# A change to a kernel

A Trainium2 kernel in raw Bass. Each change is traced through the code before it is run; then its result is given, and at the end why.

## The inputs

From the reference program:

~~~python
D_MODEL = 1024
BATCH = 1
SEQ = 1024
DEPTH = 1
GRID_W = 64
HEAD_DIM = 64
RW_HEADS = 4
RW_WIDTH = RW_HEADS * HEAD_DIM
RW_DECAY_RANK = 32
RW_ICLR_RANK = 32
RW_GATE_RANK = 64
RW_GN_EPS = 64e-5
NA_HEADS = 4
NA_WIDTH = NA_HEADS * HEAD_DIM
NA_WIN_ROWS = 8
NA_WIN_COLS = 16
MLA_HEADS = 8
MLA_Q_RANK = 256
MLA_KV_RANK = 128
MLA_NOPE_DIM = 64
MLA_ROPE_DIM = 32
MLA_V_DIM = 64
MLA_WIDTH = MLA_HEADS * MLA_V_DIM
ROPE_THETA = 10000.0
Q_BLOCK = 128
MIX_WIDTH = RW_WIDTH + NA_WIDTH + MLA_WIDTH
RW_IN = 3 * RW_WIDTH + 2 * RW_DECAY_RANK + 2 * RW_ICLR_RANK + RW_GATE_RANK
NA_IN = 3 * NA_WIDTH
MLA_IN = MLA_Q_RANK + MLA_KV_RANK + MLA_ROPE_DIM
IN_WIDTH = RW_IN + NA_IN + MLA_IN
D_FF = -(-8 * D_MODEL // (3 * 256)) * 256
DN_ALPHA = (2 * DEPTH) ** 0.25
DN_BETA = (8 * DEPTH) ** -0.25
LN_EPS = 1e-5
RMS_EPS = 1e-6
NEG_INF = -1e30
kernel_name = "hybrid_rwkv7_natten2d_mla_encoder"
~~~

The reference program's inputs, by name, type and shape:

~~~text
x: float32 [1, 1024, 1024]
ln_in_g: float32 [1024]
ln_in_b: float32 [1024]
w_in: float32 [1, 1024, 2144]
rw_mu: float32 [1, 2, 960]
rw_w0: float32 [1, 2, 256]
rw_w2: float32 [1, 2, 32, 256]
rw_a0: float32 [1, 2, 256]
rw_a2: float32 [1, 2, 32, 256]
rw_g2: float32 [1, 64, 256]
rw_k_k: float32 [1, 256]
rw_k_a: float32 [1, 256]
rw_r_k: float32 [1, 4, 64]
rw_gn_g: float32 [1, 256]
rw_gn_b: float32 [1, 256]
na_rpb: float32 [1, 4, 15, 31]
mla_q_norm_g: float32 [1, 256]
mla_w_q_b: float32 [1, 256, 768]
mla_kv_norm_g: float32 [1, 128]
mla_w_kv_b: float32 [1, 128, 1024]
w_out: float32 [1, 1024, 1024]
ln1_g: float32 [1, 1024]
ln1_b: float32 [1, 1024]
w_ffn_gate: float32 [1, 1024, 2816]
w_ffn_up: float32 [1, 1024, 2816]
w_ffn_down: float32 [1, 2816, 1024]
ln2_g: float32 [1, 1024]
ln2_b: float32 [1, 1024]
~~~

## The kernel

This version passes the check below. Parts that the changes do not touch are left out, as marked.

~~~python
from contextlib import ExitStack
import concourse.bass as bass
from concourse import mybir
F32 = mybir.dt.float32
F32R = mybir.dt.float32r
ALU = mybir.AluOpType
ACT = mybir.ActivationFunctionType
AX = mybir.AxisListType
ds = bass.ds
P = 128
T = 1024
D = 1024
NT = T // P
KT = D // P
HALF = 512
NH = T // HALF
D_FF = 2816
FT = D_FF // P
LN_EPS, RMS_EPS, GN_EPS = 1e-5, 1e-6, 64e-5
ALPHA = 2 ** 0.25
DECAY_SCALE = 0.6065306597126334
M_R, M_K, M_V, M_LORA, M_GATE, M_NQ, M_NK, M_CQ, M_CKV = 0, 2, 4, 6, 7, 8, 10, 12, 14
NM = 15
NSHIFT = 8
PW = T + 2
LEVELS = 7
C_ID, C_HEADS, C_ONES, C_REC_F, C_REC_B, C_BEFORE_F, C_BEFORE_B, C_LV = 0, 1, 2, 3, 4, 5, 6, 7
# ... lines 28 to 30 left out
PARAMS = {}
def _params():
    at = 0
    for name, n in (("ln_in_g", 8), ("ln_in_b", 8), ("mu0", 8), ("mu1", 8), ("w0", 4), ("a0", 4),
                    ("k_k", 2), ("k_a", 2), ("r_k", 2), ("gn_g", 2), ("gn_b", 2), ("qn_g", 2),
                    ("kvn_g", 1), ("ln1_g", 8), ("ln1_b", 8)):
        PARAMS[name] = (at, n)
# ... lines 38 to 43 stand in the diff
    for d in range(2):
        jobs += [(f"A{d}", "act"), (f"N{d}", "dve"), (f"KA{d}", "dve"), (f"R{d}", "dve"), (f"KR{d}", "dve")]
        jobs += [(f"tok{d}{hp}", "act") for hp in range(2)] + [(f"V{d}", "act")]
    jobs += [(f"AV{d}", "act") for d in range(2)]
# ... lines 48 to 64 left out
class Chain:
    def __init__(self, eng, sem):
        self.eng, self.sem, self.base, self.n = eng, sem, 0, 0
    def add(self, ins):
        ins.then_inc(self.sem, 1)
        self.n += 1
    def wait(self):
        self.eng.wait_ge(self.sem, self.base + self.n)
# ... lines 73 to 75 left out
    def leave(self, times):
        assert self.n == self.each, (self.n, self.each)
        self.base, self.n = self.start + times * self.each, 0
def hybrid_encoder(nc, a, out):
    with ExitStack() as ctx:
        def sb(name, cols, dt=F32):
            return ctx.enter_context(nc.sbuf_tensor(name, [P, cols], dt))
        def sem(name):
            return ctx.enter_context(nc.semaphore(name))
        resid_dram = nc.dram_tensor("resid_spill", (P, NT * D), F32, kind="Internal").ap()
# ... lines 86 to 100 stand in the diff
            at, n = PARAMS[name]
            assert i < n
            return par[rows, at + i:at + i + 1]
        ident = cst(C_ID)
        resid = reg(X0, 8192).rearrange("p (t c) -> p t c", t=NT)
        mix = reg(MIX0, 8192).rearrange("p (m t) -> p m t", m=8)
        hT = reg(HT0, 8192).rearrange("p (k t) -> p k t", k=KT)
        proj = reg(PR0, NM * PW).rearrange("p (m t) -> p m t", m=NM)
# ... lines 109 to 123 left out
        def window(row):
            first = min(max(row - 4, 0), 8)
# ... lines 126 to 139 left out
        MLA_SCALE = 96 ** -0.5
        def tok(m):
            return proj[:, m, 1:1 + T]
        def halves(ap):
            return ap.rearrange("p (h c) -> p h c", h=NH)
# ... lines 145 to 147 left out
        At, Rt, Bt, Kt = (prod[:, j] for j in range(4))
        gate_o = reg(PR0 + 16384, 2048).rearrange("p (h t) -> p h t", h=2)
        bonus = reg(PR0 + 18432, 2048).rearrange("p (h t) -> p h t", h=2)
# ... lines 151 to 158 left out
        y_out = mix[:, 0:2]
# ... lines 160 to 162 left out
        at = [ST0, ST0 + 10240]
        free = [(X0, 4096), (X0 + 6144, 2048)]
# ... lines 165 to 187 left out
                lst.append(x)
            Alev.append(four[7:9])
            AVs.append(small(256).rearrange("p (h c) -> p h c", h=2))
        def chunk(tile, d, i):
# ... lines 192 to 207 stand in the diff
        bn = stats[:, 0:NT * 12].rearrange("p (t s) -> p t s", t=NT)
        mv = stats[:, 96:96 + 2 * NT].rearrange("p (t s) -> p t s", t=NT)
        sd = stats[:, 112:120]
        rs = stats[:, 120:128]
# ... lines 212 to 247 left out
        def taken(eng, i, name, before=False):
            who = JOBS[JOB[name]][1]
            eng.wait_ge(OUT[who], i * EACH[who] + NTH[name] + (0 if before else EACH[who]))
        def computed(eng, i, name, before=False):
            eng.wait_ge(job_done, i * NJ + JOB[name] + 1 + (0 if before else NJ))
# ... lines 253 to 264 stand in the diff
        block = ctx.enter_context(nc.Block())
        @block.sync
        def _(sp):
            for t in range(NT):
                sp.dma_start(resid[:, t, :], a["x"][t]).then_inc(x_in[t], 16)
                if t == 3:
                    sp.dma_start(consts[:, :], a["consts"]).then_inc(const_in, 16)
            with sp.Fori(0, NM // NSLOT) as i:
                for s in range(NSLOT):
                    sp.wait_ge(proj_done, i * NSLOT + (s + 1))
                    sp.dma_start(w_ring[s], a["w_in"][i * NSLOT + s]).then_inc(w_in_ready[s], 16)
            sp.wait_ge(spilled, 16)
            sp.dma_start(wv_sb, a["w_nv"]).then_inc(wv_in, 16)
            sp.wait_ge(vproj_done, 4)
            sp.dma_start(na_bias, a["rpb"]).then_inc(bias_in, 16)
            sp.dma_start(rope_sb, a["rope"]).then_inc(rope_in, 16)
            for b in range(2):
                sp.dma_start(w_q[b], a["w_q"][b]).then_inc(w_head[b], 16)
                sp.dma_start(w_kv[b], a["w_kv"][b]).then_inc(w_head[b], 16)
            def head_loads(i, b, weights):
                sp.wait_ge(mt_copied, 2 * i + (b + 1))
                sp.dma_start(qT[b][96:97, :], max_row[0:NT, b, :]).then_inc(max_in[b], 16)
                if weights:
                    sp.wait_ge(pr_v, 2 * i + (b + 1))
                    sp.dma_start(w_q[b], a["w_q"][2 * i + (b + 2)]).then_inc(w_head[b], 16)
                    sp.dma_start(w_kv[b], a["w_kv"][2 * i + (b + 2)]).then_inc(w_head[b], 16)
            with sp.Fori(0, HEADS // 2 - 1) as i:
                for b in range(2):
                    head_loads(i, b, True)
            for b in range(2):
                head_loads(HEADS // 2 - 1, b, False)
# ... lines 296 to 328 stand in the diff
            pool.dma_start(par[:, :], a["params"]).then_inc(par_in, 16)
            pool.dma_start(g_row, a["rows"][0:1, :].partition_broadcast(P)).then_inc(rows_in, 16)
            pool.dma_start(b_row, a["rows"][1:2, :].partition_broadcast(P)).then_inc(rows_in, 16)
            pool.memset(proj[:, 0:NSHIFT, 0:1], 0.0).then_inc(pads, 1)
            pool.memset(proj[:, 0:NSHIFT, T + 1:T + 2], 0.0).then_inc(pads, 1)
            pool.wait_ge(rows_in, 32)
            for t in range(NT):
                pool.wait_ge(ln_tr, 8 * (t // 4 + 1))
                own.add(pool.tensor_tensor(resid[:, t, :], resid[:, t, :], g_row, ALU.mult))
                own.wait()
                pool.tensor_tensor(resid[:, t, :], resid[:, t, :], b_row, ALU.add).then_inc(resid_ready, 1)
            pool.wait_ge(resid_ready, NT)
            pool.dma_start(resid_dram, reg(X0, 8192)).then_inc(spilled, 16)
# ... lines 342 to 344 left out
            pool.wait_ge(evac_a, NM + NSLOT)
            pool.wait_ge(evac_v, NM + NSLOT)
            for n in range(NU):
# ... lines 348 to 350 left out
                for e in range(2):
                    rows = slice(64 * e, 64 * e + 64)
                    pool.tensor_copy(q_diag[rows, n % 2, 64 * e:64 * e + 64],
                                     proj[rows, M_NQ + hp, 1 + 64 * row:1 + 64 * row + 64]).then_inc(q_diag_ready, 1)
# ... lines 355 to 375 left out
            with pool.Fori(0, NT) as i:
# ... lines 377 to 384 left out
                for q in range(4):
                    d, hp = q // 2, q % 2
                    for e in range(2):
                        rows = slice(64 * e, 64 * e + 64)
# ... lines 389 to 413 left out
        def _(act):
# ... lines 415 to 419 left out
            for hf in range(2):
                for k in range(0, KT, 2):
                    act.wait_ge(ln_tr, 8 * hf + k + 1)
                    act.activation(hT[:, k, hf * HALF:(hf + 1) * HALF], bank(k), ACT.Identity,
                                   bias=pcol("ln_in_b", k), scale=pcol("ln_in_g", k)).then_inc(ln_evac_a, 1)
# ... lines 425 to 477 left out
            def head_exps(i, b, ahead, ahead2):
                for kt in range(NT):
# ... lines 480 to 482 left out
                    act.activation(halves(e_ring[(kt) % NE]), psum[:, 2 * (kt % 2):2 * (kt % 2) + 2, :], ACT.Exp,
                                   scale=MLA_SCALE).then_inc(e_ready, 1)
# ... lines 485 to 501 left out
            for j in range(8):
                act.wait_ge(z_done, j + 1)
                b = 2 * (j % 2) + 4
                act.activation(halves((Rt if j < 4 else Kt)[:, j % 4]), psum[:, b:b + 2, :], ACT.Sigmoid,
                               bias=pcol("w0" if j < 4 else "a0", j % 4)).then_inc(z_sig, 1)
# ... lines 507 to 512 left out
            for q in range(4):
# ... lines 514 to 517 left out
                act.activation(gfac[:, q], y1[b].rearrange("p (c t) -> p c t", t=P)[:, :, P - 1], ACT.Exp,
                               scale=-DECAY_SCALE).then_inc(ex_ready, 1)
                if q < 2:
                    act.activation(At[:, q], y0[b], ACT.Exp, scale=-DECAY_SCALE).then_inc(ex_ready, 1)
                    act.activation(Rt[:, q], y1[b], ACT.Exp, scale=-DECAY_SCALE).then_inc(ex_ready, 1)
                    act.activation(ex[b], y1[b], ACT.Exp, scale=DECAY_SCALE).then_inc(ex_ready, 1)
                else:
                    act.activation(At[:, q], y1[b], ACT.Exp, scale=DECAY_SCALE).then_inc(ex_ready, 1)
                    act.activation(ex[b], y0[b], ACT.Exp, scale=-DECAY_SCALE).then_inc(ex_ready, 1)
            act.sem_inc(out_a, EACH["act"])
            with act.Fori(0, NT) as i:
                for name, who in JOBS:
# ... lines 530 to 549 left out
                    else:
                        d = int(name[-1])
                        dst = AVs[d] if kind == "AV" else Us[d]
                        if kind == "AV":
                            taken(act, i, f"AZ{d}", before=True)
                        for e in range(2):
                            ins = act.activation(dst[:, :, 64 * e:64 * e + 64],
                                                 bank(bk).rearrange("p (h x) -> p h x", h=2)[:, :, 192 * e:192 * e + 64],
                                                 ACT.Copy)
# ... lines 559 to 581 stand in the diff
        def _(v):
            own = Chain(v, dve)
            for hf in range(2):
                for t in range(4 * hf, 4 * hf + 4):
                    v.wait_ge(x_in[t], 16)
                    for j in range(2):
                        own.add(v.bn_stats(bn[:, t, 6 * j:6 * j + 6], resid[:, t, j * HALF:(j + 1) * HALF]))
                    own.wait()
                    own.add(v.bn_aggr(mv[:, t, :], bn[:, t, :]))
                own.wait()
                v.tensor_scalar(mv[:, 4 * hf:4 * hf + 4, 1], mv[:, 4 * hf:4 * hf + 4, 1], LN_EPS, None,
                                ALU.add).then_inc(var_ready, 1)
            for hf in range(2):
                v.wait_ge(sd_ready, hf + 1)
                own.add(v.reciprocal(rs[:, 4 * hf:4 * hf + 4], sd[:, 4 * hf:4 * hf + 4]))
                own.wait()
                for t in range(4 * hf, 4 * hf + 4):
                    v.tensor_scalar(resid[:, t, :], resid[:, t, :], mv[:, t, 0:1], rs[:, t:t + 1],
                                    ALU.subtract, ALU.mult).then_inc(norm_ready, 1)
            v.wait_ge(par_in, 16)
            for hf in range(2):
                for k in range(1, KT, 2):
                    v.wait_ge(ln_tr, 8 * hf + k + 1)
                    v.tensor_scalar(hT[:, k, hf * HALF:(hf + 1) * HALF], bank(k), pcol("ln_in_g", k),
                                    pcol("ln_in_b", k), ALU.mult, ALU.add).then_inc(ln_evac_v, 1)
            v.sem_inc(evac_v, NSLOT)
            with v.Fori(0, NM // NSLOT) as i:
                for s in range(NSLOT):
                    v.wait_ge(proj_done, i * NSLOT + (s + 1 + NSLOT))
                    v.tensor_copy(proj[:, ds(i * NSLOT + s, 1), 1 + HALF:1 + T],
                                  bank(2 * s + 1).unsqueeze(1)).then_inc(evac_v, 1)
            for j in range(1, 4, 2):
                v.wait_ge(vproj_done, j + 1)
                v.tensor_copy(v_na[:, 2 * j:2 * j + 2, :],
                              bank(j).rearrange("p (t c) -> p t c", t=2)).then_inc(v_evac, 1)
# ... lines 617 to 629 left out
            for n in range(NU + 2):
# ... lines 631 to 642 left out
                if n >= 2:
# ... lines 644 to 650 left out
                    for e in range(2):
                        rows = slice(64 * e, 64 * e + 64)
# ... lines 653 to 784 left out
            with v.Fori(0, NT) as i:
                own.enter(i, 8)
                for name, who in JOBS:
# ... lines 788 to 794 left out
                    if kind == "N":
                        own.add(v.tensor_tensor(Wm[d], ps4, four_heads(cst(C_LVT if d == 0 else C_LV)), ALU.mult))
                        own.wait()
                        ins = v.tensor_tensor(Wm[d], Wm[d], four_heads(ident), ALU.add)
                    elif kind in ("KA", "R", "KR"):
                        dst = {"KA": KAm, "R": Rm, "KR": KRm}[kind][d]
                        mask = (C_BEFORE_F, C_BEFORE_B)[d] if kind == "KA" else (C_REC_F, C_REC_B)[d]
                        ins = v.tensor_tensor(dst, ps4, four_heads(cst(mask)), ALU.mult)
                    elif kind in ("W", "T"):
                        dst = (Wm if kind == "W" else Tm)[d]
# ... lines 805 to 809 left out
                    elif kind == "S":
                        for e in range(2):
                            rows = slice(64 * e, 64 * e + 64)
# ... lines 813 to 815 left out
                        own.wait()
                        for hp in range(2):
                            ins = v.tensor_scalar(Zs[d][:, hp, :], Zs[d][:, hp, :], sfac[:, 2 * d + hp, ds(i, 1)], None,
# ... lines 819 to 821 left out
                    else:
                        ychunk = chunk(y_out, d, i)
                        ins = v.tensor_tensor(ychunk, bank(bk, 256).rearrange("p (h t) -> p h t", h=2), ychunk, ALU.add)
                    ins.then_inc(out_v, 1)
# ... lines 826 to 848 stand in the diff
                own.wait()
                own.add(v.bn_aggr(mv[:, t, :], bn[:, t, :]))
                own.wait()
            def normalise1(hf):
                v.wait_ge(sd1, hf + 1)
                own.add(v.reciprocal(rs[:, 4 * hf:4 * hf + 4], sd[:, 4 * hf:4 * hf + 4]))
                own.wait()
                for t in range(4 * hf, 4 * hf + 4):
# ... lines 857 to 866 stand in the diff
                if t == 6:
                    transposed1(0)
                v.wait_ge(mixed, t + 1)
                v.scalar_tensor_tensor(out=halves(resid[:, t]), in0=halves(resid[:, t]), scalar=ALPHA,
                                       in1=psum[:, b:b + 2, :], op0=ALU.mult, op1=ALU.add).then_inc(sum1, 1)
                v.wait_ge(sum1, t + 1)
                variances(t)
                if t % 4 == 3:
                    hf = t // 4
# ... lines 876 to 905 stand in the diff
            for hf in range(2):
                pe.wait_ge(norm_ready, 4 * hf + 4)
                for k in range(KT):
                    if hf:
                        pe.wait_ge((ln_evac_a, ln_evac_v)[k % 2], k // 2 + 1)
                    for t in range(4):
                        mm = pe.transpose(psum[:, k, t * P:(t + 1) * P],
                                          resid[:, 4 * hf + t, k * P:(k + 1) * P], ident)
# ... lines 914 to 916 left out
            pe.sem_inc(proj_done, NSLOT)
# ... lines 918 to 928 left out
            pe.wait_ge(evac_a, NM + NSLOT)
            pe.wait_ge(evac_v, NM + NSLOT)
# ... lines 931 to 938 left out
            for n in range(NU + 3):
                if n < NU:
                    row, hp, b = n // 2, n % 2, n % 2
                    first = window(row)[0]
# ... lines 943 to 955 left out
                if 2 <= n <= NU + 1:
                    row, hp, b = (n - 2) // 2, (n - 2) % 2, n % 2
                    first = window(row)[0]
# ... lines 959 to 1062 left out
            def over_channels(b, weights, rhs):
                for hf in range(NH):
                    mm = pe.matmul(bank(b + hf), weights, rhs[:, hf * HALF:(hf + 1) * HALF], start=True, stop=True)
                return mm
# ... lines 1067 to 1085 left out
            with pe.Fori(0, NT) as i:
                for j, (name, who) in enumerate(JOBS):
# ... lines 1088 to 1149 left out
                    elif kind == "Y":
                        taken(pe, i, f"U{d}")
                        taken(pe, i, f"KR{d}")
                        for hp in range(2):
                            q = 2 * d + hp
                            cols = slice(P * hp, P * hp + P)
                            pe.matmul(psum[:, bk, cols], Zs[d][:, hp, :], chunk(Rt[:, q:q + 1], d, i)[:, 0],
                                      start=True, stop=False, skip_group_check=True)
                            for e in range(2):
                                rows, own_half = slice(64 * e, 64 * e + 64), slice(64 * e, 64 * e + 64)
# ... lines 1160 to 1163 left out
                    else:
                        for hp in range(2):
                            q = 2 * d + hp
                            cols = slice(P * hp, P * hp + P)
                            pe.matmul(psum[:, bk, cols], tokm[q][:, 0, :], Us[d][:, hp, :], start=True, stop=False)
                            mm = pe.matmul(psum[:, bk, cols], tokm[q][:, 1, :], tokv[d][:, hp, :], start=False, stop=True)
                    mm.then_inc(job_done, 1)
            taken(pe, NT - 1, "S1")
            for hp in range(2):
# ... lines 1173 to 1191 stand in the diff
                if t == 6:
                    turn1(0)
# ... lines 1194 to 1230 stand in the diff
    row, col = r[:, None], r[None, :]
    c = np.zeros((P, NC, P), np.float32)
    c[:, C_ID] = np.eye(P)
    c[:, C_HEADS] = row // 64 == col // 64
# ... lines 1235 to 1257 left out
def layout(x, ln_in_g, ln_in_b, w_in, rw_mu, rw_w0, rw_w2, rw_a0, rw_a2, rw_g2, rw_k_k, rw_k_a,
# ... lines 1259 to 1266 left out
    cols = list(range(0, 960)) + list(range(pe0, pe0 + 32)) + list(range(pe0 + 16, pe0 + 32)) + \
# ... lines 1268 to 1272 left out
    def put(name, v):
        at, n = PARAMS[name]
# ... lines 1275 to 1291 left out
        for hp in range(2):
            lora[2 * d + hp, 32 * d:32 * d + 32] = np.asarray(rw_w2)[0, d][:, hp * P:(hp + 1) * P]
            lora[4 + 2 * d + hp, 64 + 32 * d:96 + 32 * d] = np.asarray(rw_a2)[0, d][:, hp * P:(hp + 1) * P]
    for hp in range(2):
# ... lines 1296 to 1319 left out
~~~

## The check

Each version is built for the chip and then run in the instruction-level simulator with its race detector on. The run must end, and the outputs must be finite and agree with the reference within bounds. A version can fail by a data race, a semaphore race, a deadlock, NaN or inf, wrong values, a read of memory that it has not written, or a refusal by the build. The simulator fills memory that was never written with NaN and refuses most reads of bytes that still belong to an earlier tile. The race detector takes semaphore waits and drains, with what follows from them, as order. Queue order serves between TensorE's matmuls and transposes, except in the row-tile case below; on another engine it does not order a compute instruction's write after an earlier compute instruction's read, whatever the distance. It also counts as data races, when nothing orders them, two engines on one PSUM bank and 32-partition quadrant, reads included; two matmuls from different row tiles of one tiling mode into one bank and quadrant; and two Pool instructions in which different Q7 cores both read or both write the same 16 partitions, the cores being counted from each operand's start partition. A wait on an engine's compute instruction covers its earlier compute instructions. Most reads of SBUF or PSUM bytes last written under another tensor's name are refused, padding included.

## Change 1, to the kernel above

~~~diff
--- before.py
+++ after.py
@@ -38,6 +38,7 @@
         at += n
     return at
 NPAR = _params()
+EPILOGUE = (3, 6, 9, 12)
 NDR, NDC = 15, 31
 def chunk_jobs():
     jobs = []
@@ -86,15 +87,19 @@
         consts = sb("consts", NC * P)
         par = sb("par", NPAR)
         stats = sb("stats", 256)
-        q_round = sb("q_round", T, F32R)
-        k_round = sb("k_round", T, F32R)
-        arena = sb("arena", 3 * 8192 + NM * PW + 2048 + 5120)
+        arena_at = (nc.sbuf_base + 31) // 32 * 32
+        guard_at = (3 * 8192 + NM * PW + 2048 + 5120 + 7) // 8 * 8
+        arena = sb("arena", guard_at + 2 * T)
         X0, MIX0, PR0 = 0, 8192, 16384
         HT0 = PR0 + NM * PW
         VN0 = HT0 + 8192
         WK0 = VN0 + 2048
         def reg(at, cols):
             return arena[:, at:at + cols]
+        def rounded(name, at, cols):
+            return nc.alloc_sbuf_tensor_at(name, [P, cols], F32R, offset=arena_at + 4 * at)[:, :]
+        q_round = rounded("q_round", guard_at, T)
+        k_round = rounded("k_round", guard_at + T, T)
         def cst(c, n=1):
             return consts[:, c * P:(c + n) * P]
         def pcol(name, i=0, rows=slice(0, P)):
@@ -192,16 +197,25 @@
             return tile[:, :, ds(i * P if d == 0 else i * (-P) + (NT - 1) * P, P)]
         def four_heads(m):
             return m.unsqueeze(1).to_broadcast([P, 4, P])
-        w_out = reg(PR0 + 8192, 8192).rearrange("p (k c) -> p k c", k=8)
-        h1T = reg(MIX0, 8192).rearrange("p (k t) -> p k t", k=KT)
-        actT = reg(PR0, FT * T).rearrange("p (f t) -> p f t", f=FT)
-        FF0 = PR0 + FT * T
-        w_gate = [reg(FF0 + 2048 * b, 1024).rearrange("p (k c) -> p k c", k=KT) for b in range(2)]
-        w_up = [reg(FF0 + 2048 * b + 1024, 1024).rearrange("p (k c) -> p k c", k=KT) for b in range(2)]
-        ND = 4
-        w_down = [reg(FF0 + 4096 + 1024 * b, 1024) for b in range(ND)]
-        ln1_rows = [reg(FF0 + 4096 + 1024 * b, 1024) for b in range(2)]
-        ln2_rows = [reg(MIX0 + 1024 * b, 1024) for b in range(2)]
+        def tiles(n, m):
+            return n * 1024, m * 1024
+        w_out = [reg(1024 * j, 1024) for j in (16, 17, 18, 19, 44, 45, 46, 47)]
+        ln1_rows = [reg(1024 * j, 1024) for j in (20, 21)]
+        raw_w = [reg(1024 * j, 1024) for j in (22, 23)]
+        h1_hi = [rounded(f"h1_hi{k}", *tiles(24 + k, 1)) for k in range(KT)]
+        h1_lo = [rounded(f"h1_lo{k}", *tiles(32 + k, 1)) for k in range(KT)]
+        h1_tmp = [reg(1024 * 42 + HALF * j, HALF) for j in range(4)]
+        w_hi = [[rounded(f"w_hi{b}{n}", *tiles(40 + 4 * b + 2 * n, 1)) for n in range(2)] for b in range(2)]
+        w_lo = [[rounded(f"w_lo{b}{n}", *tiles(41 + 4 * b + 2 * n, 1)) for n in range(2)] for b in range(2)]
+        EARLY = 14
+        def act_tile(f):
+            return reg(1024 * (f + 8 if f < EARLY else f - EARLY), 1024)
+        wd_hi = [rounded(f"wd_hi{b}", *tiles(40 + 4 * b, 1)) for b in range(2)]
+        wd_lo = [rounded(f"wd_lo{b}", *tiles(41 + 4 * b, 1)) for b in range(2)]
+        act_hi = [rounded(f"act_hi{b}", 1024 * (42 + 4 * b), HALF) for b in range(2)]
+        act_lo = [rounded(f"act_lo{b}", 1024 * (42 + 4 * b) + HALF, HALF) for b in range(2)]
+        resid2 = reg(1024 * 24, 8192).rearrange("p (t c) -> p t c", t=NT)
+        ln2_rows = [reg(1024 * j, 1024) for j in (32, 33)]
         psum = ctx.enter_context(nc.psum_tensor("psum", [P, 8, HALF], F32))
         def bank(b, cols=HALF, rows=slice(0, P)):
             return psum[rows, b, 0:cols]
@@ -253,12 +267,16 @@
         gn_mean, gn_centred, gn_sq, gn_var, gn_ms, gn_sd, o_rw = (
             sem("gn_mean"), sem("gn_centred"), sem("gn_sq"), sem("gn_var"), sem("gn_ms"), sem("gn_sd"), sem("o_rw"))
         w_out_in, resid_in, rows1_in, rows2_in = sem("w_out_in"), sem("resid_in"), sem("rows1_in"), sem("rows2_in")
-        mixed, sum1, var1, sd1, norm1, tr1, h1_a, h1_v, resid1 = (
-            sem("mixed"), sem("sum1"), sem("var1"), sem("sd1"), sem("norm1"), sem("tr1"), sem("h1_a"), sem("h1_v"),
-            sem("resid1"))
-        w_gu_in = [sem(f"w_gu_in{b}") for b in range(2)]
-        w_down_in = [sem(f"w_down_in{b}") for b in range(ND)]
+        mixed, sum1, var1, sd1, norm1, tr1, h1_hi_ready, h1_tmp_ready, h1_lo_ready, resid1, spilled1 = (
+            sem("mixed"), sem("sum1"), sem("var1"), sem("sd1"), sem("norm1"), sem("tr1"), sem("h1_hi_ready"),
+            [sem("h1_tmp_a"), sem("h1_tmp_v")], sem("h1_lo_ready"), sem("resid1"), sem("spilled1"))
+        raw_in = [sem("gate_in"), sem("up_in")]
+        w_hi_ready = [sem("gate_hi_ready"), sem("up_hi_ready")]
+        w_lo_ready = [sem("gate_lo_ready"), sem("up_lo_ready")]
+        wd_in = [sem(f"wd_in{b}") for b in range(2)]
         ff_done, silu_ready, ff_ready = sem("ff_done"), sem("silu_ready"), sem("ff_ready")
+        wd_hi_ready, wd_lo_ready, act_hi_ready, act_lo_ready, resid2_in = (
+            sem("wd_hi_ready"), sem("wd_lo_ready"), sem("act_hi_ready"), sem("act_lo_ready"), sem("resid2_in"))
         down_k, down_done, sum2, var2, sd2, y_ready = (sem("down_k"), sem("down_done"), sem("sum2"), sem("var2"),
                                                        sem("sd2"), sem("y_ready"))
         out_sem = sem("out_written")
@@ -296,33 +314,44 @@
             sp.wait_ge(o_ready, HEADS + 1)
             sp.dma_start(lora_w, a["lora"]).then_inc(lora_in, 16)
             sp.wait_ge(out_v, (NT + 1) * EACH["dve"])
-            sp.dma_start(w_out, a["w_out"].rearrange("k p c -> p k c")).then_inc(w_out_in, 16)
+            for k in range(8):
+                sp.dma_start(w_out[k], a["w_out"][k]).then_inc(w_out_in, 16)
             sp.dma_start(reg(X0, 8192), resid_dram).then_inc(resid_in, 16)
-            sp.wait_ge(o_rw, 2)
+            for n, w in enumerate(("w_gate", "w_up")):
+                sp.dma_start(raw_w[n], a[w][0]).then_inc(raw_in[n], 16)
             for b in range(2):
                 sp.dma_start(ln1_rows[b], a["rows"][2 + b:3 + b, :].partition_broadcast(P)).then_inc(rows1_in, 16)
-            sp.sem_inc(ff_done, 2)
-            with sp.Fori(0, FT // 2) as i:
+                def gate_up_load(j, c):
+                    for n, w in enumerate(("w_gate", "w_up")):
+                        sp.wait_ge(w_lo_ready[n], 2 * j + c)
+                        sp.dma_start(raw_w[n], a[w][2 * j + c]).then_inc(raw_in[n], 16)
+                gate_up_load(0, 1)
+                gate_up_load(0, 2)
+                sp.wait_ge(resid1, NT)
+                sp.dma_start(resid_dram, reg(X0, 8192)).then_inc(spilled1, 16)
+                with sp.Fori(0, (FT - 4) // 2) as j:
+                    for b in range(2):
+                        gate_up_load(j, 3 + b)
+                gate_up_load(0, FT - 1)
                 for b in range(2):
-                    sp.wait_ge(ff_done, 2 * i + (b + 1))
-                    sp.dma_start(w_gate[b], a["w_gate"][2 * i + b]).then_inc(w_gu_in[b], 16)
-                    sp.dma_start(w_up[b], a["w_up"][2 * i + b]).then_inc(w_gu_in[b], 16)
-            sp.wait_ge(resid1, NT)
-            for n in range(2 * FT):
-                if n >= ND:
-                    quad, k = divmod(n - ND, FT)
-                    if k < FT - 1:
-                        sp.wait_ge(down_k, quad * (FT - 1) + k + 1)
-                    else:
-                        sp.wait_ge(down_done, 4 * (quad + 1))
-                sp.dma_start(w_down[n % ND], a["w_down"][n % FT]).then_inc(w_down_in[n % ND], 16)
-                if n == ND:
+                    sp.wait_ge(w_lo_ready[b], FT)
+                    sp.dma_start(raw_w[b], a["w_down"][b]).then_inc(wd_in[b], 16)
+                with sp.Fori(0, FT // 2 - 1) as j:
                     for b in range(2):
-                        sp.dma_start(ln2_rows[b], a["rows"][4 + b:5 + b, :].partition_broadcast(P)).then_inc(rows2_in, 16)
-            for t in range(NT):
-                sp.wait_ge(y_ready, t + 1)
-                sp.dma_start(out[t], resid[:, t, :]).then_inc(out_sem, 16)
-            sp.wait_ge(out_sem, 16 * NT)
+                        sp.wait_ge(wd_lo_ready, 2 * j + (b + 1))
+                        sp.dma_start(raw_w[b], a["w_down"][2 * j + (2 + b)]).then_inc(wd_in[b], 16)
+                sp.wait_ge(ff_done, FT)
+                sp.dma_start(reg(1024 * 24, 8192), resid_dram).then_inc(resid2_in, 16)
+                for b in range(2):
+                    sp.dma_start(ln2_rows[b], a["rows"][4 + b:5 + b, :].partition_broadcast(P)).then_inc(rows2_in, 16)
+                with sp.Fori(0, FT // 2) as j:
+                    for b in range(2):
+                        sp.wait_ge(wd_lo_ready, 2 * j + (FT - 1 + b))
+                        sp.dma_start(raw_w[b], a["w_down"][2 * j + b]).then_inc(wd_in[b], 16)
+                for t in range(NT):
+                    sp.wait_ge(y_ready, t + 1)
+                    sp.dma_start(out[t], resid2[:, t, :]).then_inc(out_sem, 16)
+                sp.wait_ge(out_sem, 16 * NT)
         @block.gpsimd
         def _(pool):
             own = Chain(pool, pool_own)
@@ -559,23 +588,74 @@
                     ins.then_inc(out_a, 1)
             for hp in range(2):
                 act.wait_ge(gn_centred, hp + 1)
-                act.activation(At[:, hp], Rt[:, hp], ACT.Square).then_inc(gn_sq, 1)
+                act.activation(Bt[:, hp], Kt[:, hp], ACT.Square).then_inc(gn_sq, 1)
             for hp in range(2):
                 act.wait_ge(gn_ms, hp + 1)
-                act.activation(At[:, hp], At[:, hp], ACT.Sqrt).then_inc(gn_sd, 1)
+                act.activation(Bt[:, hp], Bt[:, hp], ACT.Sqrt).then_inc(gn_sd, 1)
+            def weights_hi(n, b, j, c):
+                act.wait_ge(raw_in[n], 32 * j + 16 * (c + 1))
+                act.activation(w_hi[b][n], raw_w[n], ACT.Copy).then_inc(w_hi_ready[n], 1)
             for hf in range(2):
                 act.wait_ge(var1, hf + 1)
                 act.activation(sd[:, 4 * hf:4 * hf + 4], mv[:, 4 * hf:4 * hf + 4, 1], ACT.Sqrt).then_inc(sd1, 1)
-                for k in range(0, KT, 2):
-                    act.wait_ge(tr1, 8 * hf + k + 1)
-                    act.activation(h1T[:, k, hf * HALF:(hf + 1) * HALF], bank(4 + k % 4), ACT.Identity,
-                                   bias=pcol("ln1_b", k), scale=pcol("ln1_g", k)).then_inc(h1_a, 1)
-            with act.Fori(0, FT // 2) as i:
-                for b in range(2):
-                    act.wait_ge(ff_done, 2 * i + (b + 3))
-                    act.activation(actT[:, ds(2 * i + b, 1), :].rearrange("p f (h c) -> p (f h) c", h=NH),
-                                   psum[:, 4 * b:4 * b + 2, :], ACT.Silu).then_inc(silu_ready, 1)
-            for t in range(NT):
+                if hf == 0:
+                    weights_hi(0, 0, 0, 0)
+                for k in range(KT):
+                    hi = h1_hi[k][:, hf * HALF:(hf + 1) * HALF]
+                    if k % 2 == 0:
+                        act.wait_ge(tr1, 8 * hf + k + 1)
+                        if 8 * hf + k >= 4:
+                            act.wait_ge(h1_lo_ready, 8 * hf + k - 3)
+                        act.activation(h1_tmp[k % 4], bank(4 + k % 4), ACT.Identity,
+                                       bias=pcol("ln1_b", k), scale=pcol("ln1_g", k)).then_inc(h1_tmp_ready[0], 1)
+                        act.wait_ge(h1_tmp_ready[0], 4 * hf + k // 2 + 1)
+                    else:
+                        act.wait_ge(h1_tmp_ready[1], 4 * hf + k // 2 + 1)
+                    act.activation(hi, h1_tmp[k % 4], ACT.Copy).then_inc(h1_hi_ready, 1)
+            act.wait_ge(h1_lo_ready, 2 * KT)
+            weights_hi(1, 0, 0, 0)
+            act.wait_ge(mixed, NT)
+            for n in range(2):
+                weights_hi(n, 1, 0, 1)
+            def silu(dst, b, j, c):
+                act.wait_ge(ff_done, 2 * j + (c + 1))
+                act.activation(halves(dst), psum[:, 4 * b:4 * b + 2, :], ACT.Silu).then_inc(silu_ready, 1)
+            for first, at0, times in ((0, 8192, EARLY // 2), (EARLY, 0, (FT - EARLY) // 2 - 1)):
+                if first:
+                    act.wait_ge(spilled1, 16)
+                with act.Fori(0, times) as j:
+                    for b in range(2):
+                        silu(arena[:, ds(j * 2048 + (at0 + 1024 * b), 1024)], b, j, first + b)
+                        for n in range(2):
+                            weights_hi(n, b, j, first + b + 2)
+            def down_hi(quad, b, j, k, src):
+                act.wait_ge(wd_in[b], 16 * j + 16 * (quad * (FT // 2) + k // 2 + 1))
+                act.activation(wd_hi[b], raw_w[b], ACT.Copy).then_inc(wd_hi_ready, 1)
+                act.activation(act_hi[b], src, ACT.Copy).then_inc(act_hi_ready, 1)
+            def four_tiles(f, quad):
+                return act_tile(f)[:, HALF * quad:HALF * quad + HALF]
+            silu(act_tile(FT - 2), 0, 0, FT - 2)
+            act.wait_ge(ff_ready, 1)
+            down_hi(0, 0, 0, 0, four_tiles(0, 0))
+            silu(act_tile(FT - 1), 1, 0, FT - 1)
+            down_hi(0, 1, 0, 1, four_tiles(1, 0))
+            for quad in range(2):
+                for k in range(FT):
+                    if not quad and k < 2:
+                        continue
+                    if k >= 2:
+                        act.wait_ge(down_k, quad * (FT - 1) + k - 1)
+                    elif k == 0:
+                        act.wait_ge(down_k, FT - 1)
+                    else:
+                        act.wait_ge(down_done, 4)
+                    act.wait_ge(ff_ready, k + 1)
+                    down_hi(quad, k % 2, 0, k, four_tiles(k, quad))
+                    if quad and k in EPILOGUE:
+                        t = EPILOGUE.index(k)
+                        act.wait_ge(var2, t + 1)
+                        act.activation(sd[:, t:t + 1], mv[:, t, 1:2], ACT.Sqrt).then_inc(sd2, 1)
+            for t in range(4, NT):
                 act.wait_ge(var2, t + 1)
                 act.activation(sd[:, t:t + 1], mv[:, t, 1:2], ACT.Sqrt).then_inc(sd2, 1)
         @block.vector
@@ -826,23 +906,23 @@
                 own.leave(NT)
             for hp in range(2):
                 v.wait_ge(gn_mean, hp + 1)
-                v.scalar_tensor_tensor(out=halves(Rt[:, hp]), in0=psum[:, 2 * hp:2 * hp + 2, :], scalar=-1.0 / 64,
+                v.scalar_tensor_tensor(out=halves(Kt[:, hp]), in0=psum[:, 2 * hp:2 * hp + 2, :], scalar=-1.0 / 64,
                                        in1=halves(y_out[:, hp]), op0=ALU.mult, op1=ALU.add).then_inc(gn_centred, 1)
             for hp in range(2):
                 v.wait_ge(gn_var, hp + 1)
-                v.tensor_scalar(halves(At[:, hp]), psum[:, 4 + 2 * hp:6 + 2 * hp, :], 1.0 / 64, GN_EPS,
+                v.tensor_scalar(halves(Bt[:, hp]), psum[:, 4 + 2 * hp:6 + 2 * hp, :], 1.0 / 64, GN_EPS,
                                 ALU.mult, ALU.add).then_inc(gn_ms, 1)
             for hp in range(2):
                 v.wait_ge(gn_sd, hp + 1)
-                own.add(v.reciprocal(At[:, hp], At[:, hp]))
-                own.wait()
-                own.add(v.tensor_tensor(Rt[:, hp], Rt[:, hp], At[:, hp], ALU.mult))
-                own.wait()
-                own.add(v.tensor_scalar(Rt[:, hp], Rt[:, hp], pcol("gn_g", hp), pcol("gn_b", hp), ALU.mult, ALU.add))
-                own.wait()
-                own.add(v.tensor_tensor(Rt[:, hp], Rt[:, hp], bonus[:, hp], ALU.add))
-                own.wait()
-                v.tensor_tensor(y_out[:, hp], Rt[:, hp], gate_o[:, hp], ALU.mult).then_inc(o_rw, 1)
+                own.add(v.reciprocal(Bt[:, hp], Bt[:, hp]))
+                own.wait()
+                own.add(v.tensor_tensor(Kt[:, hp], Kt[:, hp], Bt[:, hp], ALU.mult))
+                own.wait()
+                own.add(v.tensor_scalar(Kt[:, hp], Kt[:, hp], pcol("gn_g", hp), pcol("gn_b", hp), ALU.mult, ALU.add))
+                own.wait()
+                own.add(v.tensor_tensor(Kt[:, hp], Kt[:, hp], bonus[:, hp], ALU.add))
+                own.wait()
+                v.tensor_tensor(y_out[:, hp], Kt[:, hp], gate_o[:, hp], ALU.mult).then_inc(o_rw, 1)
             def variances(t):
                 for j in range(2):
                     own.add(v.bn_stats(bn[:, t, 6 * j:6 * j + 6], resid[:, t, j * HALF:(j + 1) * HALF]))
@@ -857,10 +937,17 @@
                     v.tensor_scalar(resid[:, t, :], resid[:, t, :], mv[:, t, 0:1], rs[:, t:t + 1],
                                     ALU.subtract, ALU.mult).then_inc(norm1, 1)
             def transposed1(hf):
-                for k in range(1, KT, 2):
-                    v.wait_ge(tr1, 8 * hf + k + 1)
-                    v.tensor_scalar(h1T[:, k, hf * HALF:(hf + 1) * HALF], bank(4 + k % 4), pcol("ln1_g", k),
-                                    pcol("ln1_b", k), ALU.mult, ALU.add).then_inc(h1_v, 1)
+                for k in range(KT):
+                    if k % 2:
+                        v.wait_ge(tr1, 8 * hf + k + 1)
+                        v.tensor_scalar(h1_tmp[k % 4], bank(4 + k % 4), pcol("ln1_g", k), pcol("ln1_b", k),
+                                        ALU.mult, ALU.add).then_inc(h1_tmp_ready[1], 1)
+                    v.wait_ge(h1_hi_ready, 8 * hf + k + 1)
+                    v.tensor_tensor(h1_lo[k][:, hf * HALF:(hf + 1) * HALF], h1_tmp[k % 4],
+                                    h1_hi[k][:, hf * HALF:(hf + 1) * HALF], ALU.subtract).then_inc(h1_lo_ready, 1)
+            def weights_lo(n, b, j, c):
+                v.wait_ge(w_hi_ready[n], 2 * j + (c + 1))
+                v.tensor_tensor(w_lo[b][n], raw_w[n], w_hi[b][n], ALU.subtract).then_inc(w_lo_ready[n], 1)
             v.wait_ge(resid_in, 16)
             for t in range(NT):
                 b = 2 * (t % 2)
@@ -876,30 +963,65 @@
                     v.tensor_scalar(mv[:, 4 * hf:4 * hf + 4, 1], mv[:, 4 * hf:4 * hf + 4, 1], LN_EPS, None,
                                     ALU.add).then_inc(var1, 1)
                     normalise1(hf)
+                    if hf == 0:
+                        weights_lo(0, 0, 0, 0)
             transposed1(1)
-            v.sem_inc(ff_ready, 2)
-            with v.Fori(0, FT // 2) as i:
-                for b in range(2):
-                    v.wait_ge(silu_ready, 2 * i + (b + 1))
-                    dst = actT[:, ds(2 * i + b, 1), :].rearrange("p f (h c) -> p (f h) c", h=NH)
-                    v.tensor_tensor(dst, psum[:, 4 * b + 2:4 * b + 4, :], dst, ALU.mult).then_inc(ff_ready, 1)
-            v.wait_ge(resid1, NT)
-            for t in range(NT):
+            weights_lo(1, 0, 0, 0)
+            for n in range(2):
+                weights_lo(n, 1, 0, 1)
+            def times_up(dst, b, j, c):
+                v.wait_ge(silu_ready, 2 * j + (c + 1))
+                v.tensor_tensor(halves(dst), psum[:, 4 * b + 2:4 * b + 4, :], halves(dst), ALU.mult).then_inc(ff_ready, 1)
+            for first, at0, times in ((0, 8192, EARLY // 2), (EARLY, 0, (FT - EARLY) // 2 - 1)):
+                with v.Fori(0, times) as j:
+                    for b in range(2):
+                        times_up(arena[:, ds(j * 2048 + (at0 + 1024 * b), 1024)], b, j, first + b)
+                        for n in range(2):
+                            weights_lo(n, b, j, first + b + 2)
+            def down_lo(quad, k):
+                b, n = k % 2, quad * FT + k
+                v.wait_ge(wd_hi_ready, n + 1)
+                v.tensor_tensor(wd_lo[b], raw_w[b], wd_hi[b], ALU.subtract).then_inc(wd_lo_ready, 1)
+                v.wait_ge(act_hi_ready, n + 1)
+                v.tensor_tensor(act_lo[b], act_tile(k)[:, HALF * quad:HALF * quad + HALF], act_hi[b],
+                                ALU.subtract).then_inc(act_lo_ready, 1)
+            def sum_down(t):
                 b = 2 * (t % 4)
                 v.wait_ge(down_done, t + 1)
-                v.scalar_tensor_tensor(out=halves(resid[:, t]), in0=halves(resid[:, t]), scalar=ALPHA,
+                v.scalar_tensor_tensor(out=halves(resid2[:, t]), in0=halves(resid2[:, t]), scalar=ALPHA,
                                        in1=psum[:, b:b + 2, :], op0=ALU.mult, op1=ALU.add).then_inc(sum2, 1)
+            def finish(t):
                 v.wait_ge(sum2, t + 1)
-                variances(t)
+                for j in range(2):
+                    own.add(v.bn_stats(bn[:, t, 6 * j:6 * j + 6], resid2[:, t, j * HALF:(j + 1) * HALF]))
+                own.wait()
+                own.add(v.bn_aggr(mv[:, t, :], bn[:, t, :]))
+                own.wait()
                 v.tensor_scalar(mv[:, t, 1:2], mv[:, t, 1:2], LN_EPS, None, ALU.add).then_inc(var2, 1)
+                own.add(v.scalar_tensor_tensor(out=resid2[:, t], in0=resid2[:, t], scalar=mv[:, t, 0:1],
+                                               in1=ln2_rows[0], op0=ALU.subtract, op1=ALU.mult))
                 v.wait_ge(sd2, t + 1)
-                v.wait_ge(rows2_in, 32)
                 own.add(v.reciprocal(rs[:, t:t + 1], sd[:, t:t + 1]))
-                own.add(v.scalar_tensor_tensor(out=resid[:, t], in0=resid[:, t], scalar=mv[:, t, 0:1],
-                                               in1=ln2_rows[0], op0=ALU.subtract, op1=ALU.mult))
-                own.wait()
-                v.scalar_tensor_tensor(out=resid[:, t], in0=resid[:, t], scalar=rs[:, t:t + 1],
+                own.wait()
+                v.scalar_tensor_tensor(out=resid2[:, t], in0=resid2[:, t], scalar=rs[:, t:t + 1],
                                        in1=ln2_rows[1], op0=ALU.mult, op1=ALU.add).then_inc(y_ready, 1)
+            times_up(act_tile(FT - 2), 0, 0, FT - 2)
+            down_lo(0, 0)
+            times_up(act_tile(FT - 1), 1, 0, FT - 1)
+            for k in range(1, FT):
+                down_lo(0, k)
+            down_lo(1, 0)
+            v.wait_ge(resid2_in, 16)
+            for t in range(4):
+                sum_down(t)
+            v.wait_ge(rows2_in, 32)
+            for k in range(1, FT):
+                down_lo(1, k)
+                if k in EPILOGUE:
+                    finish(EPILOGUE.index(k))
+            for t in range(4, NT):
+                sum_down(t)
+                finish(t)
         @block.tensor
         def _(pe):
             pe.wait_ge(const_in, 16)
@@ -1173,19 +1295,19 @@
                 over_channels(2 * hp, cst(C_HEADS), y_out[:, hp]).then_inc(gn_mean, 1)
             for hp in range(2):
                 pe.wait_ge(gn_sq, hp + 1)
-                over_channels(4 + 2 * hp, cst(C_HEADS), At[:, hp]).then_inc(gn_var, 1)
+                over_channels(4 + 2 * hp, cst(C_HEADS), Bt[:, hp]).then_inc(gn_var, 1)
             def turn1(hf):
                 pe.wait_ge(norm1, 4 * hf + 4)
                 for k in range(KT):
                     n = 8 * hf + k
                     if n >= 4:
-                        pe.wait_ge((h1_a, h1_v)[k % 2], (n - 4) // 2 + 1)
+                        pe.wait_ge(h1_tmp_ready[k % 2], (n - 4) // 2 + 1)
                     for t in range(4):
                         mm = pe.transpose(psum[:, 4 + k % 4, t * P:(t + 1) * P],
                                           resid[:, 4 * hf + t, k * P:(k + 1) * P], ident)
                     mm.then_inc(tr1, 1)
             pe.wait_ge(o_rw, 2)
-            pe.wait_ge(w_out_in, 16)
+            pe.wait_ge(w_out_in, 16 * 8)
             for t in range(NT):
                 if t >= 2:
                     pe.wait_ge(sum1, t - 1)
@@ -1194,37 +1316,49 @@
                 for hf in range(NH):
                     for k in range(8):
                         mm = pe.matmul(bank(2 * (t % 2) + hf), mix[:, k, t * P:(t + 1) * P],
-                                       w_out[:, k, hf * HALF:(hf + 1) * HALF], start=(k == 0), stop=(k == 7))
+                                       w_out[k][:, hf * HALF:(hf + 1) * HALF], start=(k == 0), stop=(k == 7))
                 mm.then_inc(mixed, 1)
             turn1(1)
-            pe.wait_ge(h1_a, 8)
-            pe.wait_ge(h1_v, 8)
-            with pe.Fori(0, FT // 2) as i:
+            pe.wait_ge(h1_lo_ready, 2 * KT)
+            def gate_up(b, j, c):
+                for n in range(2):
+                    pe.wait_ge(w_lo_ready[n], 2 * j + (c + 1))
+                    for hf in range(NH):
+                        cols = slice(hf * HALF, (hf + 1) * HALF)
+                        for k in range(KT):
+                            for i, (w, x) in enumerate(((w_hi, h1_hi), (w_hi, h1_lo), (w_lo, h1_hi))):
+                                mm = pe.matmul(bank(4 * b + 2 * n + hf), w[b][n][:, P * k:P * k + P], x[k][:, cols],
+                                               start=(k == 0 and i == 0), stop=(k == KT - 1 and i == 2))
+                mm.then_inc(ff_done, 1)
+            gate_up(0, 0, 0)
+            gate_up(1, 0, 1)
+            with pe.Fori(0, FT // 2 - 1) as j:
                 for b in range(2):
-                    pe.wait_ge(w_gu_in[b], i * 32 + 32)
-                    pe.wait_ge(ff_ready, 2 * i + (b + 1))
-                    for n, w in enumerate((w_gate[b], w_up[b])):
-                        for hf in range(NH):
-                            for k in range(KT):
-                                mm = pe.matmul(bank(4 * b + 2 * n + hf), w[:, k, :],
-                                               h1T[:, k, hf * HALF:(hf + 1) * HALF], start=(k == 0), stop=(k == KT - 1))
-                    mm.then_inc(ff_done, 1)
-            pe.wait_ge(ff_ready, FT + 2)
+                    pe.wait_ge(ff_ready, 2 * j + (b + 1))
+                    gate_up(b, j, b + 2)
+            def down(b, j, n, ends=None, free=None):
+                pe.wait_ge(wd_lo_ready, 2 * j + (n + 1))
+                pe.wait_ge(act_lo_ready, 2 * j + (n + 1))
+                for t in range(4):
+                    if free:
+                        pe.wait_ge(free, t + 1 if free is sum2 else FT - 1 + t // 2)
+                    for hf in range(NH):
+                        for i, (x, w) in enumerate(((act_hi, wd_hi), (act_hi, wd_lo), (act_lo, wd_hi))):
+                            mm = pe.matmul(bank(2 * t + hf), x[b][:, t * P:(t + 1) * P],
+                                           w[b][:, hf * HALF:(hf + 1) * HALF],
+                                           start=(free is not None and i == 0), stop=(ends is not None and i == 2))
+                    if ends:
+                        mm.then_inc(down_done, 1)
+                if not ends:
+                    mm.then_inc(down_k, 1)
             for quad in range(2):
-                for k in range(FT):
-                    n = quad * FT + k
-                    pe.wait_ge(w_down_in[n % ND], 16 * (n // ND + 1))
-                    for t in range(4):
-                        if quad and k == 0:
-                            pe.wait_ge(sum2, t + 1)
-                        for hf in range(NH):
-                            mm = pe.matmul(bank(2 * t + hf), actT[:, k, (4 * quad + t) * P:(4 * quad + t + 1) * P],
-                                           w_down[n % ND][:, hf * HALF:(hf + 1) * HALF],
-                                           start=(k == 0), stop=(k == FT - 1))
-                        if k == FT - 1:
-                            mm.then_inc(down_done, 1)
-                    if k < FT - 1:
-                        mm.then_inc(down_k, 1)
+                down(0, 0, quad * FT, free=sum2 if quad else ff_ready)
+                down(1, 0, quad * FT + 1)
+                with pe.Fori(0, FT // 2 - 2) as j:
+                    for b in range(2):
+                        down(b, j, quad * FT + 2 + b)
+                down(0, 0, quad * FT + FT - 2)
+                down(1, 0, quad * FT + FT - 1, ends=down_done)
 def tables():
     import numpy as np
     r = np.arange(P)
~~~

### Trace

1. Hunks in order.
 - `EPILOGUE = (3, 6, 9, 12)`: new constant.
 - Allocation: `q_round` and `k_round` move inside a longer `arena` at `guard_at`, through `rounded`.
 - Buffers: `w_out`, `ln1_rows`, `raw_w`, hi/lo pairs for h1, gate/up, down and activations, `act_tile`, `resid2`, `ln2_rows`, all on 1024-column tiles.
 - Semaphores: `h1_*`, `raw_in`, `w_hi_ready`, `w_lo_ready`, `wd_*`, `act_*`, `spilled1`, `resid2_in`.
 - SP: the whole tail from `w_out` to `out_sem` is rewritten; `sp.wait_ge(o_rw, 2)` goes.
 - ACT: group norm scratch becomes `Bt`/`Kt`; hi copies; silu; down copies.
 - DVE: the same scratch move, lo parts, `sum_down`, `finish`.
 - PE: three F32R products per term, in `gate_up` and `down`.

2. Space and layout. NM*PW = 15 × 1026 = 15390. The old arena is 24576 + 15390 + 2048 + 5120 = 47134 columns, so `guard_at` = 47136 and the arena has 49184. Tile 47 ends at 49152, inside. The two round buffers keep their 2048 columns, so growth is two columns plus alignment. Tiles 46 and 47 lie over the round buffers, and `w_out[6]`, `w_out[7]` are DMA-written under the arena's name before PE reads them under it.

3. Does early loading of `w_out`, `ln1_rows` and `raw_w`, now without the `o_rw` wait, overwrite live group norm data? `gate_o` is tiles 32–33, `bonus` 34–35, `y_out` 8–9. The place of `prod` is left out; the scratch move to `Bt`/`Kt` fits tiles 24–31, clear of 16–23. The loads follow `sp.wait_ge(out_v, (NT + 1) * EACH["dve"])`. Nothing printed contradicts this.

4. h1 ring, slots `h1_tmp[k % 4]`. At n = 4 ACT waits `h1_lo_ready` ≥ 1, the lo part of n = 0. At n = 5 DVE overwrites slot 1, read by its own lo of n = 1. It has waited `h1_hi_ready` ≥ 5, which includes the hi of n = 3, and ACT waited there for `h1_tmp_ready[1]` ≥ 2, a DVE instruction later than that lo. Covered. PE bank reuse at n = 5 waits `h1_tmp_ready[1]` ≥ 1, the reader of n = 1; at n = 15 it waits for 6, the reader of n = 11. Correct.

5. SP tail, by hand. The context lines are

 `for b in range(2):`
 `    sp.dma_start(ln1_rows[b], a["rows"][2 + b:3 + b, :]...).then_inc(rows1_in, 16)`

 The `for` stands at 12 spaces and its `dma_start` at 16. What depth has `def gate_up_load(j, c):`? Sixteen. `gate_up_load(0, 1)`, `sp.wait_ge(resid1, NT)`, the Fori loops and the final `sp.wait_ge(out_sem, 16 * NT)` also stand at 16. All of them are therefore in the body of the loop over `b`. Nothing returns to 12 spaces before `@block.gpsimd` at 8.

6. First trip, b = 0. SP issues `ln1_rows[0]`, so `rows1_in` reaches 16. It then issues gate/up chunk 1 after `w_lo_ready[n]` ≥ 1, chunk 2 after ≥ 2, and comes to `sp.wait_ge(resid1, NT)`, 8. The DMA for `ln1_rows[1]` belongs to the second trip, after the whole first body, final output wait included.

7. Can `resid1` reach 8 without row 1? Printed ACT, DVE and PE lines contain no increment of `resid1` and no use of `ln1_rows`. The remaining user is Pool, whose lines for this are left out. The printed first-norm analogue is `pool.wait_ge(rows_in, 32)`, then a multiply by `g_row` and an add of `b_row` that increments `resid_ready`. `rows1_in` totals 32 over two rows, and the second norm needs both. With a wait for 32, Pool stands at 16 and never increments `resid1`. SP waits on Pool, and Pool on SP's next trip.

8. Do the other engines end up stuck too? `spilled1` comes after the `resid1` wait, and gate/up loads for c ≥ 3 as well. ACT's `weights_hi` for chunk 3 waits `raw_in` ≥ 64, but only chunks 0 to 2 were loaded (48). DVE waits on `w_hi_ready`, PE on `w_lo_ready`. All engines stop. Before that point SP's two early `gate_up_load` calls do get through: `w_lo_ready[0]` = 1 comes at t = 3, and the others after `transposed1(1)`, none of which needs SP.

9. Remaining places, taken as if the tail ran once. `act_tile(12)` and `act_tile(13)` cover `ln1_rows`; `ff_done` ≥ 13 needs chunk 12, loaded after `resid1`, so that is ordered. Tiles 0–7 wait for `spilled1`. Chunks: loop one does silu 0..13 and weights 2..15, loop two silu 14..19 and weights 16..21; 20 and 21 follow by hand.

10. Down phase. `down_k` rises 21 times per quad. At quad 1, k = 0 ACT waits for 21 (k = 20 of quad 0), at k = 1 for `down_done` ≥ 4, at k = 2 for `down_k` ≥ 22. Each names the previous user of its slot. PE starts banks 0–3 at `ff_ready` ≥ 21 and banks 4–7 at 22, then in quad 1 after `sum2`. `finish(0)` meets ACT's `sd2` at k = 3 on both sides. `resid2` is loaded after `ff_done` ≥ 22, when h1 is no longer read. No fault there.

11. Operands. F32R tiles are written by ACT copies or DVE subtractions before the matmuls read them under the same names. The raw weight load goes into a flat `[P, 1024]` view where the old one was split; the passing `qT[b][96:97, :]` load from an 8-row source shows a DMA whose shapes differ.

12. Weighing. The fault met first is the loop body that swallowed the rest of SP's stream: row 1 of the norm's parameters is queued behind a wait on work that needs it. It holds on every schedule. The one unseen link is Pool's wait on `rows1_in`; without it Pool would read a row not yet loaded. The forecast is a deadlock.

Verdict before the run: it deadlocks (chance of passing: 3 in 100).

### Result

The version deadlocked.

~~~text
DeadlockException: Deadlock detected!
simulate(): machine quiescent with 44 timeline(s) still parked — deadlock:
  core 0 I-1848: parked on SemWait { wait: SyncWait { sync_type: semaphore, id: 228, ant_name: Some("gate_in"), wait_mode: sem_ge_reg, wait_value: None, wait_reg: Some("Activation_tmp_1845") }, receive_overhead_ns: 8 }
  core 0 I-206: parked on SemWait { wait: SyncWait { sync_type: semaphore, id: 226, ant_name: Some("resid1"), wait_mode: sem_ge_imm, wait_value: Some(8), wait_reg: None }, receive_overhead_ns: 0 }
  core 0 I-3430: parked on SemWait { wait: SyncWait { sync_type: semaphore, id: 230, ant_name: Some("gate_hi_ready"), wait_mode: sem_ge_reg, wait_value: None, wait_reg: Some("DVE_tmp_3427") }, receive_overhead_ns: 7 }
  core 0 I-6177: parked on SemWait { wait: SyncWait { sync_type: semaphore, id: 232, ant_name: Some("gate_lo_ready"), wait_mode: sem_ge_reg, wait_value: None, wait_reg: Some("PE_tmp_6174") }, receive_overhead_ns: 29 }
[cut]
~~~

## Trying a fix

Steps 5 to 8 found this fault. SP, I-206, is parked on `resid1` ≥ 8 in the first trip of the `ln1_rows` loop; ACT on `gate_in`, DVE on `gate_hi_ready` and PE on `gate_lo_ready` follow. The tail must run once, after both row loads.

~~~diff
--- before.py
+++ after.py
@@ -322,35 +322,35 @@
             for b in range(2):
                 sp.dma_start(ln1_rows[b], a["rows"][2 + b:3 + b, :].partition_broadcast(P)).then_inc(rows1_in, 16)
-                def gate_up_load(j, c):
-                    for n, w in enumerate(("w_gate", "w_up")):
-                        sp.wait_ge(w_lo_ready[n], 2 * j + c)
-                        sp.dma_start(raw_w[n], a[w][2 * j + c]).then_inc(raw_in[n], 16)
-                gate_up_load(0, 1)
-                gate_up_load(0, 2)
-                sp.wait_ge(resid1, NT)
-                sp.dma_start(resid_dram, reg(X0, 8192)).then_inc(spilled1, 16)
-                with sp.Fori(0, (FT - 4) // 2) as j:
-                    for b in range(2):
-                        gate_up_load(j, 3 + b)
-                gate_up_load(0, FT - 1)
+            def gate_up_load(j, c):
+                for n, w in enumerate(("w_gate", "w_up")):
+                    sp.wait_ge(w_lo_ready[n], 2 * j + c)
+                    sp.dma_start(raw_w[n], a[w][2 * j + c]).then_inc(raw_in[n], 16)
+            gate_up_load(0, 1)
+            gate_up_load(0, 2)
+            sp.wait_ge(resid1, NT)
+            sp.dma_start(resid_dram, reg(X0, 8192)).then_inc(spilled1, 16)
+            with sp.Fori(0, (FT - 4) // 2) as j:
                 for b in range(2):
-                    sp.wait_ge(w_lo_ready[b], FT)
-                    sp.dma_start(raw_w[b], a["w_down"][b]).then_inc(wd_in[b], 16)
-                with sp.Fori(0, FT // 2 - 1) as j:
-                    for b in range(2):
-                        sp.wait_ge(wd_lo_ready, 2 * j + (b + 1))
-                        sp.dma_start(raw_w[b], a["w_down"][2 * j + (2 + b)]).then_inc(wd_in[b], 16)
-                sp.wait_ge(ff_done, FT)
-                sp.dma_start(reg(1024 * 24, 8192), resid_dram).then_inc(resid2_in, 16)
+                    gate_up_load(j, 3 + b)
+            gate_up_load(0, FT - 1)
+            for b in range(2):
+                sp.wait_ge(w_lo_ready[b], FT)
+                sp.dma_start(raw_w[b], a["w_down"][b]).then_inc(wd_in[b], 16)
+            with sp.Fori(0, FT // 2 - 1) as j:
                 for b in range(2):
-                    sp.dma_start(ln2_rows[b], a["rows"][4 + b:5 + b, :].partition_broadcast(P)).then_inc(rows2_in, 16)
-                with sp.Fori(0, FT // 2) as j:
-                    for b in range(2):
-                        sp.wait_ge(wd_lo_ready, 2 * j + (FT - 1 + b))
-                        sp.dma_start(raw_w[b], a["w_down"][2 * j + b]).then_inc(wd_in[b], 16)
-                for t in range(NT):
-                    sp.wait_ge(y_ready, t + 1)
-                    sp.dma_start(out[t], resid2[:, t, :]).then_inc(out_sem, 16)
-                sp.wait_ge(out_sem, 16 * NT)
+                    sp.wait_ge(wd_lo_ready, 2 * j + (b + 1))
+                    sp.dma_start(raw_w[b], a["w_down"][2 * j + (2 + b)]).then_inc(wd_in[b], 16)
+            sp.wait_ge(ff_done, FT)
+            sp.dma_start(reg(1024 * 24, 8192), resid_dram).then_inc(resid2_in, 16)
+            for b in range(2):
+                sp.dma_start(ln2_rows[b], a["rows"][4 + b:5 + b, :].partition_broadcast(P)).then_inc(rows2_in, 16)
+            with sp.Fori(0, FT // 2) as j:
+                for b in range(2):
+                    sp.wait_ge(wd_lo_ready, 2 * j + (FT - 1 + b))
+                    sp.dma_start(raw_w[b], a["w_down"][2 * j + b]).then_inc(wd_in[b], 16)
+            for t in range(NT):
+                sp.wait_ge(y_ready, t + 1)
+                sp.dma_start(out[t], resid2[:, t, :]).then_inc(out_sem, 16)
+            sp.wait_ge(out_sem, 16 * NT)
         @block.gpsimd
         def _(pool):
~~~

Both `ln1_rows` loads now precede the wait on `resid1`, so `rows1_in` can reach 32, and the tail issues each load and output once. The gate, up and down counts match their waits: 22 chunks, then 22 per quad. The remaining risk is a data race or a name clash on the shared tiles that the deadlock hid; recounted reuse shows none, so a pass is likely. Chance of passing: 88 in 100.

The patched version passed the check.

The pass confirms that moving the tail out of the `ln1_rows` loop removes the deadlock and that no second fault was hidden from this check; the patched version was not run on a chip. It cures the fault: both row loads are issued before the wait on `resid1`, each wait of the tail keeps its threshold and only the second copy that the loop over `b` emitted goes, and the hi/lo products and early weight loads stay. The run does not show the left-out Pool lines.

## Why change 1 failed

A wait cannot be met if its increment needs work queued behind it on the same engine. The rule comes from the code: SP issues its stream in order. Before the change the body of the `for b in range(2):` over `ln1_rows` held its DMA alone, and `sp.wait_ge(resid1, NT)` stood after it. On a chip (not run) this would likely hang as well: the Trainium skill's page on debugging hangs names an unsatisfiable set of semaphore waits as a cause.

The trace in hindsight. The forecast of a deadlock was right. Steps 5 and 6 decided it.

One aside in step 8 is false: "none of which needs SP". For `gate_up_load(0, 2)` `w_lo_ready` must reach 2, and `weights_hi` for chunk 1 waits `raw_in` ≥ 32, which SP's own `gate_up_load(0, 1)` supplies. SP has already issued that load, so the conclusion stands.

Step 7 rested on left-out Pool lines and an analogy with the first norm; the park on `resid1` and the repair support it, though the printed part of the message shows no Pool wait. Step 3's place for `prod` was a guess; the patched version keeps the early loads that rest on it, and it passed.

To carry over. When a change rewrites the tail of an engine's stream, check the indentation of what follows a short loop: a wait swallowed into the body can hold back the loop's later DMA that the wait itself depends on.
